# A change to a kernel

A Trainium2 kernel in Tile. Each change is traced through the code before it is run; then its result is given, and at the end why.

## The inputs

From the reference program:

~~~python
D_MODEL = 1024
BATCH = 1
SEQ = 2048
DEPTH = 1
DEC_BATCH = 1
DEC_SEQ = 64
PAST_LEN = 512
CHUNK = 64
D_MIX = D_MODEL
SSM_WIDTH = D_MIX // 2
SSM_GROUP = 16
SSM_GROUPS = SSM_WIDTH // SSM_GROUP
SSM_STATE = 64
SSM_BLOCK = 128
ATTN_WIDTH = D_MIX - SSM_WIDTH
HEAD_DIM = 64
N_HEADS = ATTN_WIDTH // HEAD_DIM
Q_BLOCK = 128
ATTN_SCALE = HEAD_DIM ** -0.5
NORM_EPS = 1e-6
IN_WIDTH = 2 * SSM_WIDTH + 4 * ATTN_WIDTH + N_HEADS
IN_SPLITS = [SSM_WIDTH, 2 * SSM_WIDTH, 2 * SSM_WIDTH + ATTN_WIDTH, 2 * SSM_WIDTH + 2 * ATTN_WIDTH,
             2 * SSM_WIDTH + 3 * ATTN_WIDTH, 2 * SSM_WIDTH + 4 * ATTN_WIDTH]
kernel_name = 'hymba_s5_fox_stream_step'
~~~

The reference program's inputs, by name, type and shape:

~~~text
x_prompt: float32 [1, 2048, 1024]
x_sample: float32 [1, 64, 1024]
cache_k: float32 [1, 1, 512, 8, 64]
cache_v: float32 [1, 1, 512, 8, 64]
cache_logf: float32 [1, 1, 512, 8]
state_ssm_re: float32 [1, 1, 32, 64]
state_ssm_im: float32 [1, 1, 32, 64]
c_prompt: float32 [1, 1024]
c_sample: float32 [1, 1024]
w_ada: float32 [1, 1024, 3072]
b_ada: float32 [1, 3072]
norm_g: float32 [1, 1024]
w_in: float32 [1, 1024, 3080]
b_f: float32 [1, 8]
q_norm_g: float32 [1, 64]
k_norm_g: float32 [1, 64]
ssm_log_dt: float32 [1, 32]
ssm_a_re: float32 [1, 32, 64]
ssm_a_im: float32 [1, 32, 64]
ssm_b_re: float32 [1, 32, 64, 16]
ssm_b_im: float32 [1, 32, 64, 16]
ssm_c_re: float32 [1, 32, 16, 64]
ssm_c_im: float32 [1, 32, 16, 64]
ssm_d: float32 [1, 32, 16]
w_glu: float32 [1, 512, 512]
b_glu: float32 [1, 512]
w_out: float32 [1, 1024, 1024]
~~~

## The kernel

This version passes the check below. Parts that the changes do not touch are left out, as marked.

~~~python
import math
from contextlib import ExitStack
from types import SimpleNamespace
import concourse.bass as bass
import concourse.tile as tile
from concourse import mybir
F32 = mybir.dt.float32
F32R = mybir.dt.float32r
BF16 = mybir.dt.bfloat16
AF = mybir.ActivationFunctionType
ALU = mybir.AluOpType
AX = mybir.AxisListType
PSUM = bass.MemoryType.PSUM
DRAM = bass.MemoryType.DRAM
P = 128
D = 1024
KT = D // P
SEQ = 2048
DEC = 64
NT = SEQ + DEC
PAST = 512
G = 32
NS = 64
PG = 16
SW = 512
H = 8
# ... lines 27 to 29 left out
NEG = -1e30
PI = math.pi
TC = 8
NCH = SEQ // TC
NCS = DEC // TC
# ... lines 35 to 42 stand in the diff
AHEAD = 2000
GATE_AT = 1
SETUP_AT = 3
LOGF_AT = 7
S5_STEPS = 3
# ... lines 48 to 55 left out
R_A1 = (110.25, 200)
R_GLU = (24, 62)
R_CST = (200, 207.75)
class Region:
    def __init__(self, nc, *segs, bufs=1):
        self.nc = nc
        self.segs = []
        self.add(segs)
        self.bufs = bufs
        self.rings = {}
    def add(self, segs):
        self.segs += [[int(1024 * a), int(1024 * b)] for a, b in segs]
    def take(self, n):
        for s in self.segs:
            if s[1] - s[0] >= n:
                s[0] += n
# ... lines 72 to 78 stand in the diff
        if key not in self.rings:
            self.ring(key, -(-n // 32) * 32, bufs or self.bufs)
        size, i, slots, made = self.rings[key]
        self.rings[key][1] += 1
        assert n <= size
        at = slots[i % len(slots)]
        if (at, n, dtype) not in made:
            made[at, n, dtype] = self.nc.alloc_sbuf_tensor_at(
                "%s_%d_%d" % (key, at, len(made)), [P, math.prod(shape[1:])], dtype, offset=SBUF + at).ap()
        return shaped(made[at, n, dtype], shape, dtype)
class Banks:
    def __init__(self, mem, *banks):
        self.banks = [mem[b] for b in banks]
    def tile(self, shape, dtype, name=None, tag=None):
        t = self.hold()
        self.free(t)
        return shaped(t[:, :math.prod(shape[1:])], shape, dtype)
    def hold(self):
        return self.banks.pop(0)
    def free(self, t):
        self.banks.append(t)
# ... lines 100 to 108 left out
def Step(tc, a, o, ctx):
    nc = tc.nc
    V, S, PL, PE = nc.vector, nc.scalar, nc.gpsimd, nc.tensor
    def pool(name, bufs=1, space=None, es=ctx, **kw):
        if space is not None:
            kw["space"] = space
        return es.enter_context(tc.tile_pool(name=name, bufs=bufs, **kw))
    def bc(ap, shape):
        return ap.to_broadcast(shape)
    def padd(out, x, y, op=ALU.add):
        PL.tensor_tensor(out, x, y, op=op)
# ... lines 120 to 125 left out
    k_p = o["k_p"][0, 0].rearrange("t h d -> t (h d)")
    v_p = o["v_p"][0, 0].rearrange("t h d -> t (h d)")
    k_s = o["k_s"][0, 0].rearrange("t h d -> t (h d)")
    v_s = o["v_s"][0, 0].rearrange("t h d -> t (h d)")
    ck = a["cache_k"][0, 0].rearrange("t h d -> t (h d)")
    cv = a["cache_v"][0, 0].rearrange("t h d -> t (h d)")
# ... lines 132 to 136 left out
    dram = pool("dram", 1, DRAM)
    u_d = dram.tile([NT, SW], F32, name="u_d")
    q_d = dram.tile([NT, SW], F32, name="q_d")
    z_d = dram.tile([D, NT], F32, name="z_d")
    ys_d = dram.tile([NT, SW], F32, name="ys_d")
    ma_d = dram.tile([SW, NT], F32, name="ma_d")
# ... lines 143 to 150 stand in the diff
    PL.affine_select(out=ident, in_=ident, compare_op=ALU.not_equal, fill=1.0, base=0,
                     pattern=[[-1, P]], channel_multiplier=1)
    identr = cst.tile([P, P], F32R, name="identr")
    V.tensor_copy(identr, ident)
    identb = cst.tile([P, P], BF16, name="identb")
    V.tensor_copy(identb, ident)
    ones = cst.tile([P, P], F32, name="ones")
    V.memset(ones, 1.0)
    triu = cst.tile([P, P], F32, name="triu")
# ... lines 160 to 177 stand in the diff
                     pattern=[[-1, P]], channel_multiplier=1)
    PL.affine_select(out=rj, in_=rj, compare_op=ALU.not_equal, fill=-1.0, base=-64,
                     pattern=[[-1, P]], channel_multiplier=1)
    kg = cst.tile([P, HD], F32, name="kg")
    qg = cst.tile([P, HD], F32, name="qg")
    bfb = cst.tile([P, H], F32, name="bfb")
    def params():
        nc.sync.dma_start(bfb, a["b_f"][0].partition_broadcast(P))
        nc.sync.dma_start(kg, a["k_norm_g"][0].partition_broadcast(P))
        nc.sync.dma_start(qg, a["q_norm_g"][0].partition_broadcast(P))
        V.tensor_scalar(qg, qg, HD ** -0.5, None, op0=ALU.mult)
    mhalf = cst.tile([P, 1], F32, name="mhalf")
    V.memset(mhalf, -0.5)
    mcol = cst.tile([P, 52], F32, name="mcol")
    gsc = cst.tile([P, KT, 2], F32, name="gsc")
    shf = cst.tile([P, KT, 2], F32, name="shf")
# ... lines 194 to 200 stand in the diff
            V.tensor_copy(hi, x)
        else:
            S.copy(hi, x)
        if el is V:
            V.tensor_tensor(lo, x, hi, op=ALU.subtract)
        else:
            padd(lo, x, hi, ALU.subtract)
# ... lines 208 to 211 left out
    def table(name):
        seen = [i for i in nc.cur_bb.bb.instructions if isinstance(i, mybir.InstActivation) and i.func in old]
# ... lines 214 to 218 left out
    def logexp(out, x, func, **kw):
        tc.add_manual_dep(S.activation(out, x, func, **kw).ins, both[0].name, nosync)
    both = []
    def mm3(ps, ah, al, bh, bl, first, last):
        PE.matmul(ps, ah, bh, start=first, stop=False)
        PE.matmul(ps, ah, bl, start=False, stop=False)
        PE.matmul(ps, al, bh, start=False, stop=last)
# ... lines 226 to 228 left out
        nc, V, S, PL, PE, a = e.nc, e.V, e.S, e.PL, e.PE, e.a
        self.e = e
        self.sb = sb = Region(e.nc, R_S5C)
        self.wp = Region(e.nc, (R_S5K[0], R_S5U[1] - 4), (18, 36), (54, 72), bufs=4)
        self.ps = Banks(e.psum, 5, 6, 7)
        rows = sb.tile([P, P], F32, name="rows")
# ... lines 235 to 242 left out
        pt = self.ps.tile([P, 512], F32, name="pt")
# ... lines 244 to 249 left out
        V.tensor_scalar(sg, th, 0.5, 0.5, op0=ALU.mult, op1=ALU.add)
# ... lines 251 to 263 left out
        nc, V, S, PL, PE = e.nc, e.V, e.S, e.PL, e.PE
        mt = self.mt
        w = self.wp.tile([P, KT, 512], F32, name="wada")
        for k2 in range(2):
# ... lines 268 to 271 left out
        pm = self.ps.tile([P, 512], F32, name="pm")
# ... lines 273 to 279 left out
            pt = self.ps.tile([P, 512], F32, name="pt")
# ... lines 281 to 286 left out
                pt = self.ps.tile([P, 512], F32, name="pt")
                PE.matmul(pt[:32], self.sel[:, s], ms, start=True, stop=True)
                gt = self.sb.tile([1, 512], F32, name="gt", bufs=2)
# ... lines 290 to 299 left out
class InProj:
# ... lines 301 to 307 left out
        self.ps = Banks(e.psum, 2, 3, 4)
# ... lines 309 to 317 left out
        nc, V, S = e.nc, e.V, e.S
        xs = []
        for t0, r, s in self.tiles(g)[i0:i0 + 2]:
# ... lines 321 to 331 left out
        nc, V, S, PL, PE = e.nc, e.V, e.S, e.PL, e.PE
        hi = self.ht.tile([P, KT, 576], F32R, tag="hi", name="hi")
        lo = self.ht.tile([P, KT, 576], F32R, tag="lo", name="lo")
        self.h[g] = (hi, lo)
        ts = self.tiles(g)
# ... lines 337 to 344 left out
                pt = self.pst.tile([P, 2, 256], F32, tag="tr", name="tr")
# ... lines 346 to 357 left out
        hi, lo = [], []
# ... lines 359 to 372 left out
    def natural(self, kind, part, gs, w=None):
        e = self.e
        nc, V, S, PL, PE = e.nc, e.V, e.S, e.PL, e.PE
        base = {"u": 0, "q": 1024, "k": 1536, "v": 2048}[kind] + 256 * part
        f = kind == "u" and part == 0
        wh, wl, n = w or self.weights([base] + ([3072] if f else []), [256] + ([8] if f else []))
        c0 = 256 * part
        for g in gs:
            hi, lo = self.h[g]
            ts = self.tiles(g)
            for i, (t0, r, s) in enumerate(ts):
                pm = self.ps.tile([P, 512], F32, tag="mm", name="mm")
# ... lines 385 to 392 left out
                else:
# ... lines 394 to 396 left out
                    S.activation(t[:r], pm[:r, :256], AF.Square)
                    V.tensor_reduce(ss[:r], tv, axis=AX.X, op=ALU.add)
                    e.rsq(ss[:r], ss[:r], HD)
                    gw = e.qg if kind == "q" else e.kg
                    V.tensor_tensor(tv, pv, e.bc(ss[:r].unsqueeze(2), [r, 4, HD]), op=ALU.mult)
                    V.tensor_tensor(tv, tv, gw[:r].unsqueeze(1).to_broadcast([r, 4, HD]), op=ALU.mult)
# ... lines 403 to 409 stand in the diff
        wh, wl, n = self.weights([base], [256])
        for g in gs:
            hi, lo = self.h[g]
            for c in range(2):
                row = 256 * part + P * c
                for t0, w in ([(0, 512)] if g < 3 else [(0, 288), (288, 288)]):
                    pm = self.ps.tile([P, 512], F32, tag="mm", name="mm")
                    for k in range(KT):
                        cs = slice(c * P, c * P + P)
                        e.mm3(pm[:, :w], wh[k][:, cs], wl[k][:, cs], hi[:, k, t0:t0 + w], lo[:, k, t0:t0 + w],
                              k == 0, k == KT - 1)
                    th = self.ev.tile([P, 512], F32, tag="th", name="th")
                    if e.both:
                        V.tensor_scalar(th[:, :w], pm[:, :w], -40.0, None, op0=ALU.max)
                        e.logexp(th[:, :w], th[:, :w], AF.Exp, scale=-1.0)
                        e.logexp(th[:, :w], th[:, :w], AF.Ln, bias=1.0)
                        e.logexp(th[:, :w], th[:, :w], AF.Exp, scale=-1.0)
                        V.scalar_tensor_tensor(th[:, :w], th[:, :w], 2.0, pm[:, :w], op0=ALU.mult, op1=ALU.mult)
                    else:
# ... lines 429 to 434 stand in the diff
        sb = self.ev
        lf = e.lf
        ab = sb.tile([P, 17, H], F32, tag="lab", name="lab", bufs=1)
        S.activation(ab, lf, AF.Abs)
        e.logexp(ab, ab, AF.Exp, scale=-1.0)
        e.logexp(ab, ab, AF.Ln, bias=1.0)
        V.scalar_tensor_tensor(lf, lf, 0.0, ab, op0=ALU.min, op1=ALU.subtract)
# ... lines 442 to 447 left out
        for src, n, c0 in ((lf, 16, 0), (cl, 5, 16)):
            w = n * H
            sv = src[:, :n].rearrange("p t h -> p (t h)")
            pc = ps.tile([P, 512], F32, name="pc")
            PE.matmul(pc[:, :w], e.triu, sv, start=True, stop=True)
            pt = ps.tile([P, 512], F32, name="pt")
            PE.matmul(pt[:, :w], e.ones, sv, start=True, stop=True)
            off = sb.tile([P, 16, H], F32, tag="off", name="off", bufs=1)
# ... lines 456 to 467 stand in the diff
        self.cp = Region(e.nc, R_S5C)
        self.kp = Region(e.nc, R_S5K, bufs=2)
        self.wk = Region(e.nc, R_S5W, bufs=2)
        self.up = Region(e.nc, R_S5U, R_X, bufs=2)
        self.ps = Banks(e.psum, 5, 6, 7)
    def setup(self):
        e = self.e
        nc, V, S, PL, PE, a = e.nc, e.V, e.S, e.PL, e.PE, e.a
        cp = self.cp
        sb = Region(e.nc, (R_S5K[0], R_S5U[1]))
        def tl(name, shape, p=sb):
            return p.tile([P] + shape, F32, name=name)
        rows = tl("prow", [4, P])
# ... lines 481 to 488 left out
        pt = self.pst.tile([P, 512], F32, tag="tr", name="tr")
# ... lines 490 to 499 left out
        def ts(out, x, s1, s2=None, op0=ALU.mult, op1=ALU.add):
# ... lines 501 to 509 left out
        S.activation(self.r8, lam, AF.Exp, scale=float(TC))
        ang = tl("ang", [G])
        tt(ang, aim, dt, ALU.mult)
        kk = tl("kk", [G])
        ts(kk, ang, 1.0 / (2 * PI))
        ts(kk, kk, 12582912.0, op0=ALU.add)
# ... lines 516 to 536 left out
        hs = tl("hs", [G])
        S.activation(hs, ang, AF.Sin, scale=0.5)
# ... lines 539 to 565 left out
        r0 = (tl("wa", [G]), tl("wb", [G]))
# ... lines 567 to 637 left out
            pt = self.pst.tile([P, 512], F32, tag="tr", name="tr")
# ... lines 639 to 650 left out
        nc, V, S, PL, PE = e.nc, e.V, e.S, e.PL, e.PE
        gs = slice(GS * s, GS * s + GS)
# ... lines 653 to 661 left out
        pt = self.pst.tile([P, 512], F32, tag="tr", name="tr")
# ... lines 663 to 672 left out
        pt = self.pst.tile([P, 512], F32, tag="tr", name="tr")
# ... lines 674 to 676 left out
        kd = wk.tile([P, 2 * TC - 1, PG], F32, tag="kd", name="kd", bufs=1)
# ... lines 678 to 695 left out
        for eng, out, x, y, op in ((V, co, bi, br, ALU.subtract), (PL, si, br, bi, ALU.add)):
            ov = out[:, :, 0:NCH].rearrange("p g (a b) -> p g a b", b=16)
            tmp = wk.tile(sh, F32, tag="tmp", name="tmp", bufs=1)
# ... lines 699 to 723 left out
        nc, V, S, PL, PE = e.nc, e.V, e.S, e.PL, e.PE
# ... lines 725 to 732 left out
            pt = self.pst.tile([P, 512], F32, tag="tr", name="tr")
# ... lines 734 to 768 left out
        V.tensor_tensor(aa, aa, bb, op=ALU.add)
# ... lines 770 to 772 left out
        nc, V, S, PL, PE = e.nc, e.V, e.S, e.PL, e.PE
# ... lines 774 to 797 left out
    def final(self):
        e = self.e
        nc, V, S, PL, PE = e.nc, e.V, e.S, e.PL, e.PE
# ... lines 801 to 804 left out
        pt = self.pst.tile([P, 512], F32, tag="tr", name="tr")
        PE.matmul(pt[:2 * G, :P], ab[:, 0], e.ident, start=True, stop=False)
        PE.matmul(pt[:2 * G, :P], ab[:, 1], e.rj, start=False, stop=True)
        xo = self.cp.tile([P, P], F32, tag="xo", name="xo", bufs=1)
        V.tensor_copy(xo[:2 * G], pt[:2 * G, :P])
        for s, n in enumerate("ps"):
            nc.sync.dma_start(e.o["re_" + n].rearrange("l b g n -> (l b g) n"), xo[G * s:G * s + G, 0:64])
            nc.sync.dma_start(e.o["im_" + n].rearrange("l b g n -> (l b g) n"), xo[G * s:G * s + G, 64:128])
# ... lines 813 to 896 stand in the diff
        if qt < 4:
            nc.sync.dma_start(qn, e.q_d[512 * qt:512 * qt + 512, c].rearrange("(t p) c -> p t c", p=P))
# ... lines 899 to 949 stand in the diff
        lead = None
        for j, (dst, lhs, rhs) in enumerate(ops):
            with ExitStack() as c:
                if lead is not None:
                    c.enter_context(e.tc.issue_after(lead.ins))
                    c.enter_context(e.tc.high_priority(offset=AHEAD))
                x = e.PE.matmul(dst, lhs, rhs, start=first and j < 2, stop=last and j >= n - 2, skip_group_check=True)
            lead = lead or x
    def attend(self, hp, qt, pieces, q):
# ... lines 959 to 1022 stand in the diff
        e.logexp(w[:, :n], pt[:, :n], AF.Ln, scale=2.0)
        e.logexp(w[:, :n], w[:, :n], AF.Exp, scale=-1.0)
# ... lines 1025 to 1036 stand in the diff
            hp, qt = order[i]
            for kd in kinds(qt):
                if (hp, kd) not in kv:
                    last = max(j for j, t in enumerate(order) if t[0] == hp and kd in kinds(t[1]))
                    kv[hp, kd] = yield from self.keys(hp, kd, last)
            first[i] = [kv[hp, kd] for kd in kinds(qt)], (yield from self.queries(hp, qt, i))
# ... lines 1043 to 1056 stand in the diff
                a = operands(i + 1) if i + 1 < len(order) else iter(())
                n = na[i + 1] if i + 1 < len(order) else 0
                d = b = 0
                for wait in guard(i):
                    yield wait
                    b += not wait
                    while not wait and d < n * b / nb[i]:
                        wait = next(a, None)
                        d += not wait
# ... lines 1066 to 1110 stand in the diff
                    count -= 1
            next(main, None)
            self.cur = i + 1
        for _ in ahead:
            pass
class Glu:
# ... lines 1117 to 1121 left out
    def steps(self):
        e = self.e
        nc, V, S, PL, PE = e.nc, e.V, e.S, e.PL, e.PE
# ... lines 1125 to 1127 left out
        for k in range(0, 4, 2):
            st = wk.tile([P, 2, SW], F32, tag="yn", name="wgs", bufs=1)
            nc.sync.dma_start(st, e.w_glu[P * k:P * k + 256].rearrange("(k p) c -> p k c", p=P))
            e.split(st, wh[:, k:k + 2], wl[:, k:k + 2])
        for t0, w in self.groups:
            ts = [(i, min(P, w - P * i)) for i in range((w + P - 1) // P)]
# ... lines 1134 to 1141 left out
                pt = self.pst.tile([P, 2, 256], F32, tag="tr", name="gtr")
# ... lines 1143 to 1153 left out
            for j in range(2):
# ... lines 1155 to 1158 left out
                bank = self.pst.hold()
                pg = shaped(bank, [P, 2, 256], F32)
                for c in range(2):
                    cs = slice((2 * j + c) * P, (2 * j + c + 1) * P)
                    for k in range(4):
                        _, yh, yl = yt[k // 2]
# ... lines 1165 to 1171 left out
                e.logexp(xw, xw, AF.Ln, bias=1.0)
                e.logexp(xw, xw, AF.Exp, scale=-1.0)
                e.pmul(xw, xw, yt[j][0][:, :, :w])
                e.pmul(xw, xw, z[:, :, :w])
                nc.sync.dma_start(e.ms_d[256 * j:256 * j + 256, t0:t0 + w].rearrange("(k p) t -> p k t", p=P), xw)
                yield
class Out:
# ... lines 1179 to 1185 stand in the diff
        e = self.e
        for k in range(KT):
            for n in range(2):
                h, l = (self.mem[0].tile([P, 512], F32R, name="o%s%d%d" % (x, k, n)) for x in "hl")
                st = self.mem[0].tile([P, 512], F32, name="ost", bufs=3)
                e.nc.sync.dma_start(st, e.w_out[P * k:P * k + P, 512 * n:512 * n + 512])
                e.split(st, h, l, eh=e.V)
                self.oh[k, n] = h, l
                yield
    def steps(self, tiles):
        e = self.e
        nc, V, S, PL, PE = e.nc, e.V, e.S, e.PL, e.PE
        wk = self.mem[1]
        for i in tiles:
            t0, r, s = (P * i, P, 0) if i < 16 else (SEQ, DEC, 1)
# ... lines 1201 to 1226 left out
def body(tc, a, o):
    with ExitStack() as top:
        e = Step(tc, a, o, top)
        ip = InProj(e)
        s5 = S5(e)
        ip.pst = s5.pst = Banks(e.psum, 0, 1)
# ... lines 1233 to 1241 left out
        kc = {}
        done = [0]
# ... lines 1244 to 1257 left out
        for half in ((0, 1), (2, 3)):
# ... lines 1259 to 1266 left out
            for part in range(10):
# ... lines 1268 to 1270 left out
                if not half[0] and part == SETUP_AT:
                    s5.setup()
                    kc.update({0: s5.consts(0), 1: s5.consts(1)})
                if half[0] and part == LOGF_AT:
                    while done[0] <= NSET:
                        s5_step()
# ... lines 1277 to 1291 stand in the diff
        "c_sample", "w_ada", "b_ada", "norm_g", "w_in", "b_f", "q_norm_g", "k_norm_g", "ssm_log_dt", "ssm_a_re",
        "ssm_a_im", "ssm_b_re", "ssm_b_im", "ssm_c_re", "ssm_c_im", "ssm_d", "w_glu", "b_glu", "w_out"]
_OUTS = [("y_p", (1, SEQ, D)), ("y_s", (1, DEC, D)), ("k_p", (1, 1, SEQ, H, HD)), ("v_p", (1, 1, SEQ, H, HD)),
         ("lf_p", (1, 1, SEQ, H)), ("re_p", (1, 1, G, NS)), ("im_p", (1, 1, G, NS)), ("k_s", (1, 1, DEC, H, HD)),
         ("v_s", (1, 1, DEC, H, HD)), ("lf_s", (1, 1, DEC, H)), ("re_s", (1, 1, G, NS)), ("im_s", (1, 1, G, NS))]
# ... lines 1297 to 1306 left out
    for i, (name, shape) in enumerate(_OUTS):
# ... lines 1308 to 1312 left out
~~~

## The check

Each version is built for the chip and then run in the instruction-level simulator with its race detector on. The run must end, and the outputs must be finite and agree with the reference within bounds. A version can fail by a data race, a semaphore race, a deadlock, NaN or inf, wrong values, a read of memory that it has not written, or a refusal by the build. The simulator fills memory that was never written with NaN and refuses most reads of bytes that still belong to an earlier tile. Tile gives a tile its slot at its first write; tiles of one tag take their slots in the order in which the code first writes them, while other ready work may be reordered; a deadlock over slots is found when the kernel is built.

## Change 1, to the kernel above

~~~diff
--- before.py
+++ after.py
@@ -35,8 +35,7 @@
 GS = 2
 NSET = G // GS
 SBUF = 16512
-BUFS = dict(kn=2, kx=2, qn=2, q1=1, q2=2, sa=4, s1=5, s2=4, kw=8, ks=28, vt=8, p=9)
-LEAD = 60
+LEAD = 25
 PVG = 2
 DIV = 2
 GL = 16
@@ -72,7 +71,7 @@
                 return s[0] - n
         raise ValueError("region too small for %d bytes: %s" % (n, self.segs))
     def ring(self, tag, size, bufs):
-        self.rings[tag] = [size, 0, [self.take(size) for _ in range(bufs)], {}]
+        self.rings.setdefault(tag, [size, 0, [], {}])[2].extend(self.take(size) for _ in range(bufs))
     def tile(self, shape, dtype, name=None, tag=None, bufs=None):
         n = math.prod(shape[1:]) * (2 if dtype == BF16 else 4)
         key = tag or name
@@ -143,8 +142,10 @@
     ms_d = dram.tile([SW, NT], F32, name="ms_d")
     gt_d = dram.tile([2, D], F32, name="gt_d")
     kd_d = dram.tile([NSET, 32 * GS * (2 * TC - 1), PG], F32, name="kd_d")
+    cb_d = dram.tile([H, 21 * P], F32, name="cb_d")
     cst = Region(nc, R_CST)
-    psum = [pool("bank%d" % i, 1, PSUM).tile([P, 512], F32, name="bank%d" % i) for i in range(8)]
+    twin = [pool("twin%d" % i, 1, PSUM).tile([P, 1024], F32, name="twin%d" % i) for i in range(4)]
+    psum = [twin[i // 2][:, 512 * (i % 2):512 * (i % 2) + 512] for i in range(8)]
     tmp = Region(nc, (0, 2))
     ident = cst.tile([P, P], F32, name="ident")
     PL.memset(ident, 0.0)
@@ -160,18 +161,22 @@
     PL.memset(triu, 1.0)
     PL.affine_select(out=triu, in_=triu, compare_op=ALU.is_ge, fill=0.0, base=0,
                      pattern=[[1, P]], channel_multiplier=-1)
-    mskf = tmp.tile([P, P], F32, name="mskf")
-    V.memset(mskf, 0.0)
-    PL.affine_select(out=mskf, in_=mskf, compare_op=ALU.is_ge, fill=NEG, base=0,
-                     pattern=[[-1, P]], channel_multiplier=1)
-    m_qk = cst.tile([P, P], BF16, name="m_qk")
-    V.tensor_copy(m_qk, mskf)
-    mskt = tmp.tile([P, P], F32, name="mskt")
-    V.memset(mskt, 0.0)
-    PL.affine_select(out=mskt, in_=mskt, compare_op=ALU.is_ge, fill=NEG, base=0,
-                     pattern=[[1, P]], channel_multiplier=-1)
-    m_kq = cst.tile([P, P], BF16, name="m_kq")
-    V.tensor_copy(m_kq, mskt)
+    swap = tmp.tile([P, P], F32, name="swap")
+    PL.memset(swap, 0.0)
+    for base in (64, -64):
+        PL.affine_select(out=swap, in_=swap, compare_op=ALU.not_equal, fill=1.0, base=base,
+                         pattern=[[-1, P]], channel_multiplier=1)
+    idb = [identb, cst.tile([P, P], BF16, name="identw")]
+    V.tensor_copy(idb[1], swap)
+    m_qk, m_kq = ([cst.tile([P, P], BF16, name="%s%d" % (x, i)) for i in range(2)] for x in ("m_qk", "m_kq"))
+    for sign, m in ((1, m_qk), (-1, m_kq)):
+        for base in (0, 64, -64):
+            x = tmp.tile([P, P], F32, name="msk")
+            V.memset(x, 0.0)
+            PL.affine_select(out=x, in_=x, compare_op=ALU.is_ge, fill=NEG, base=sign * base,
+                             pattern=[[-sign, P]], channel_multiplier=sign)
+            r = slice(0, 64) if base == 64 else slice(64, P) if base else slice(0, P)
+            V.tensor_copy(m[int(base != 0)][r], x[r])
     rj = cst.tile([P, P], F32, name="rj")
     PL.memset(rj, 0.0)
     PL.affine_select(out=rj, in_=rj, compare_op=ALU.not_equal, fill=1.0, base=64,
@@ -194,7 +199,7 @@
     hbg = cst.tile([P, 4], F32, name="hbg")
     lf = cst.tile([P, 17, H], F32, name="lf")
     V.memset(lf, 0.0)
-    cn = cst.tile([P, 21, H, 4], F32R, name="cn")
+    cm = cst.tile([P, H, 21], F32, name="cm")
     def split(x, hi, lo, eh=None, el=None):
         eh = eh or S
         if eh is V:
@@ -403,7 +408,7 @@
                 out_p, out_s = {"u": (e.u_d[:SEQ], e.u_d[SEQ:]), "q": (e.q_d[:SEQ], e.q_d[SEQ:]),
                                 "k": (e.k_p, e.k_s), "v": (e.v_p, e.v_s)}[kind]
                 nc.sync.dma_start(out_p[t0:t0 + r, c0:c0 + 256] if s == 0 else out_s[:, c0:c0 + 256], t[:r])
-    def gates(self, part, gs):
+    def gates(self, part, gs, between=None):
         e = self.e
         nc, V, S, PL, PE = e.nc, e.V, e.S, e.PL, e.PE
         base = (512 if part < 2 else 2560) + 256 * (part % 2)
@@ -429,6 +434,8 @@
                         S.activation(th[:, :w], pm[:, :w], AF.Tanh, scale=0.5)
                         V.scalar_tensor_tensor(th[:, :w], th[:, :w], 1.0, pm[:, :w], op0=ALU.add, op1=ALU.mult)
                     nc.sync.dma_start(e.z_d[row:row + P, 512 * g + t0:512 * g + t0 + w], th[:, :w])
+                    if between:
+                        between()
     def logf(self, ps):
         e = self.e
         nc, V, S, PL, PE = e.nc, e.V, e.S, e.PL, e.PE
@@ -456,12 +463,8 @@
             V.memset(off[:, 0], 0.0)
             for t in range(1, n):
                 V.tensor_tensor(off[:, t], off[:, t - 1], pt[:, (t - 1) * H:t * H], op=ALU.add)
-            cm = sb.tile([P, 16, H], F32, tag="lab", name="cm", bufs=1)
-            V.scalar_tensor_tensor(cm[:, :n], off[:, :n], -1.0, pc[:, :w].rearrange("p (t h) -> p t h", h=H),
-                                   op0=ALU.mult, op1=ALU.subtract)
-            V.tensor_copy(e.cn[:, c0:c0 + n, :, 0], e.bc(e.ones[:, 0:1].unsqueeze(2), [P, n, H]))
-            V.tensor_copy(e.cn[:, c0:c0 + n, :, 1], cm[:, :n])
-            V.tensor_tensor(e.cn[:, c0:c0 + n, :, 2], cm[:, :n], e.cn[:, c0:c0 + n, :, 1], op=ALU.subtract)
+            V.scalar_tensor_tensor(e.cm.rearrange("p h t -> p t h")[:, c0:c0 + n], off[:, :n], -1.0,
+                                   pc[:, :w].rearrange("p (t h) -> p t h", h=H), op0=ALU.mult, op1=ALU.subtract)
 class S5:
     def __init__(self, e):
         self.e = e
@@ -813,84 +816,112 @@
 class Attn:
     def __init__(self, e):
         self.e = e
-        self.mem = Region(e.nc, R_A1, (R_GLU[1], R_A1[0]), (0, R_GLU[0]), bufs=2)
-        for tag, kb in (("kn", 2), ("kx", 4.125), ("qn", 2), ("q1", 4.125), ("q2", 2.125), ("sa", 2), ("s1", 2),
-                        ("s2", 2), ("kw", 0.25), ("ks", 2), ("vt", 2)):
-            self.mem.ring(tag, int(1024 * kb), BUFS[tag])
-        self.taken, self.until, self.cur = {}, {}, 0
-        self.pst, self.pst_, self.po = (Banks(e.psum, *b) for b in ((5, 6, 0, 7, 1), (2, 3), (4,)))
-        V = e.V
-        qc = self.mem.tile([P, 4], F32, name="qc", bufs=1)
-        V.memset(qc, 1.0)
-        V.memset(qc[:, 0:1], 0.0)
-        self.qc = self.mem.tile([P, 4], F32R, name="qcr", bufs=1)
-        V.tensor_copy(self.qc, qc)
-    def claim(self, pool, shape, tag, bufs, last, dtype=F32R):
+        self.mem = mem = Region(e.nc, R_A1, (R_GLU[1], R_A1[0]), (0, R_GLU[0]), bufs=2)
+        mem.ring("kn", 2048, 2)
+        mem.ring("qn", 2048, 2)
+        self.kb = mem.tile([P, 20 * P + DEC], F32R, name="kb", bufs=1)
+        self.mq = [mem.tile([P, 4, 73], F32R, name="mq%d" % hp, bufs=1) for hp in range(4)]
+        for tag, kb, n in (("qs", 2, 6), ("sm", 2, 3), ("pb", 1, 2), ("kw", 0.25, 4), ("vn", 0.5, 2), ("cw", 0.5, 2),
+                           ("cb", 4, 3), ("vt", 2, 2), ("ks", 2, 13), ("cb", 4, 3), ("vt", 2, 5), ("ks", 2, 5),
+                           ("p", 4, 5), ("acc", 4, 2)):
+            mem.ring(tag, int(1024 * kb), n)
+        self.taken, self.until, self.cur, self.seen = {}, {}, 0, 0
+        self.given = []
+        self.pst, self.po = (Banks(e.psum, *b) for b in ((4, 5, 6), (7,)))
+        self.st = 0
+    def bias(self):
+        e = self.e
+        nc, V, S, PE = e.nc, e.V, e.S, e.PE
+        zero = self.mem.tile([P, 512], F32, tag="kn", name="zero")
+        V.memset(zero, 0.0)
+        one = self.mem.tile([P, 8], F32, tag="cw", name="one")
+        V.memset(one, 1.0)
+        at = self.mem.rings["ks"][2]
+        tmp = Region(e.nc, (at[0] / 1024, at[0] / 1024 + 20))
+        cx = tmp.tile([P, 21, P], F32R, name="cx")
+        for t in range(0, 21, 4):
+            n = min(4, 21 - t)
+            V.tensor_copy(cx[:, t:t + n], zero.rearrange("p (t c) -> p t c", c=P)[:, :n])
+        ct = tmp.tile([P, 2, P], F32, name="ct")
+        cf = e.cm.rearrange("p h t -> p (h t)")
+        pt = self.pst.tile([P, 512], F32, tag="tr", name="tr")
+        PE.transpose(pt[:, :P], cf[:, :P], e.ident)
+        PE.transpose(pt[:21 * H - P, P:2 * P], cf[:, P:], e.ident)
+        V.tensor_copy(ct[:, 0], pt[:, :P])
+        V.tensor_copy(ct[:21 * H - P, 1], pt[:21 * H - P, P:2 * P])
+        rows = e.cb_d.rearrange("h (t p) -> (h t) p", p=P)
+        nc.sync.dma_start(rows[:P], ct[:, 0])
+        nc.sync.dma_start(rows[P:], ct[:21 * H - P, 1])
+        for h in range(2):
+            V.tensor_copy(cx[:, :, 64 * h], e.bc(one[:, 0:1], [P, 21]))
+            c = e.cm.rearrange("p (a b) t -> p t a b", b=2)[:, :, :, h]
+            hi, lo = (cx[:, :, 64 * h + 1:64 * h + 9].rearrange("p t (a b) -> p t a b", b=2)[:, :, :, i] for i in range(2))
+            V.tensor_copy(hi, c)
+            V.tensor_tensor(lo, c, hi, op=ALU.subtract)
+        for t in range(0, 21, 4):
+            n = min(4, 21 - t)
+            pt = self.pst.tile([P, 512], F32R, tag="tr", name="trr")
+            for i in range(n):
+                PE.transpose(pt[:, i * P:i * P + P], cx[:, t + i], e.identr)
+            w = min(512, 20 * P + DEC - t * P)
+            S.copy(self.kb[:, t * P:t * P + w], pt[:, :w])
+        for hp, m in enumerate(self.mq):
+            V.tensor_copy(m, zero[:, :292].rearrange("p (t c) -> p t c", t=4))
+            for h in range(2):
+                V.tensor_copy(m[:, :, 64 * h + 2 * hp + 1:64 * h + 2 * hp + 3], one.rearrange("p (t c) -> p t c", t=4))
+        for _ in range(3):
+            V.tensor_copy(self.mem.tile([P, 512], F32R, tag="sm", name="sm"), zero)
+    def claim(self, shape, tag, last, dtype=F32R):
+        bufs = len(self.mem.rings[tag][2])
         n = self.taken.get(tag, 0)
-        while self.until.get((tag, n % bufs), -1) >= self.cur:
+        while self.until.get((tag, n % bufs), -1) >= (self.seen if tag[0] == "c" else self.cur):
             yield True
         self.taken[tag] = n + 1
         self.until[tag, n % bufs] = last
-        return pool.tile(shape, dtype, name=tag, bufs=bufs)
+        return self.mem.tile(shape, dtype, tag=tag, name=tag)
     def slots(self, tag):
         n, _, at, _ = self.mem.rings[tag]
         return [(o / 1024, (o + n) / 1024) for o in at]
-    def unused(self, tag, per):
-        at = self.slots(tag)
-        used = {(3 * per + i) % len(at) for i in range(per)}
-        return [x for i, x in enumerate(at) if i not in used]
-    def tp(self, src, rows, cols, nt, dst, eng):
-        e = self.e
-        pt = self.pst.tile([P, 512], F32R, tag="tr", name="trr")
+    def spare(self, *tags):
+        new = [x for tag in tags for i, x in enumerate(self.slots(tag))
+               if self.until[tag, i] < (self.seen if tag[0] == "c" else self.cur) and x not in self.given]
+        self.given += new
+        return new
+    def turned(self, x, nt, rows, hi, lo):
+        e = self.e
+        pt = self.pst.tile([P, 512], F32, tag="tr", name="tr")
         for t in range(nt):
-            e.PE.transpose(pt[:cols, t * P:t * P + rows], src(t), e.identr[:rows, :rows])
+            e.PE.transpose(pt[:, t * P:t * P + rows], x[:rows, t], e.ident[:rows, :rows])
         w = (nt - 1) * P + rows
-        if eng is e.S:
-            e.S.copy(dst[:cols, :w], pt[:cols, :w])
-        else:
-            e.V.tensor_copy(dst[:cols, :w], pt[:cols, :w])
+        e.S.copy(hi[:, :w], pt[:, :w])
+        e.V.tensor_tensor(lo[:, :w], pt[:, :w], hi[:, :w], op=ALU.subtract)
     def keys(self, hp, kind, last):
         e = self.e
         nc, V, S, PL = e.nc, e.V, e.S, e.PL
         c = slice(hp * P, hp * P + P)
-        nt, rows = (1, DEC) if kind == "n" else (4, P)
+        new = kind == "n"
+        nt, rows = (1, DEC) if new else (4, P)
+        w = nt * rows
+        t0 = 20 if new else 16 if kind == "c" else 4 * kind
         kn = self.mem.tile([P, 4, P], F32, tag="kn", name="kn")
-        if kind == "n":
-            vt = yield from self.claim(self.mem, [P, 1, P], "vn", 2, last, F32)
-        else:
-            vt = yield from self.claim(self.mem, [P, 4, P], "vt", BUFS["vt"], last, F32)
-        if kind == "n":
+        vt = yield from self.claim([P, nt, P], "vn" if new else "vt", last, F32)
+        if new:
             nc.sync.dma_start(kn[:rows, 0], e.k_s[:, c])
             nc.sync.dma_start(vt[:rows, 0], e.v_s[:, c])
-            t0 = 20
         else:
-            kd, vd, t0 = (e.ck, e.cv, 16) if kind == "c" else (e.k_p, e.v_p, 4 * kind)
-            r0 = 0 if kind == "c" else 512 * kind
+            kd, vd, r0 = (e.ck, e.cv, 0) if kind == "c" else (e.k_p, e.v_p, 512 * kind)
             nc.sync.dma_start(kn, kd[r0:r0 + 512, c].rearrange("(t p) c -> p t c", p=P))
             nc.sync.dma_start(vt, vd[r0:r0 + 512, c].rearrange("(t p) c -> p t c", p=P))
-        kx = self.mem.tile([P, 4, 2, 132], F32R, tag="kx", name="kx")
-        kv = kn[:rows, :nt].rearrange("p t (h d) -> p t h d", h=2)
-        V.tensor_copy(kx[:rows, :nt, :, 64:128], kv)
-        e.padd(kx[:rows, :nt, :, 0:64], kv, kx[:rows, :nt, :, 64:128], ALU.subtract)
-        V.tensor_copy(kx[:rows, :nt, :, 128:131], e.cn[:rows, t0:t0 + nt, 2 * hp:2 * hp + 2, 0:3])
-        res = []
-        for h in range(2):
-            kk = []
-            for _ in range(2):
-                if kind == "n":
-                    kk.append((yield from self.claim(self.mem, [P, 64], "kw", BUFS["kw"], last)))
-                else:
-                    kk.append((yield from self.claim(self.mem, [P, 512], "ks", BUFS["ks"], last)))
-            k1, k2 = kk
-            self.tp(lambda t: kx[:rows, t, h, 0:128], rows, P, nt, k1, S)
-            yield
-            self.tp(lambda t: kx[:rows, t, h, 64:131], rows, 67, nt, k2, S)
-            yield
-            res.append((k1, k2))
-        return res, vt, nt, rows, kind
+        cb = yield from self.claim([P, 2, w], "cw" if new else "cb", last, F32)
+        nc.sync.dma_start(cb, e.cb_d[2 * hp:2 * hp + 2, t0 * P:t0 * P + w].partition_broadcast(P))
+        hi = yield from self.claim([P, w], "kw" if new else "ks", last)
+        lo = yield from self.claim([P, w], "kw" if new else "ks", last)
+        self.turned(kn, nt, rows, hi, lo)
+        yield
+        return hi, lo, vt, cb, self.kb[:, t0 * P:], nt, rows, kind
     def queries(self, hp, qt, i):
         e = self.e
-        nc, V, S, PL, PE = e.nc, e.V, e.S, e.PL, e.PE
+        nc = e.nc
         c = slice(hp * P, hp * P + P)
         nt = 4 if qt < 4 else 1
         qn = self.mem.tile([P, 4, P], F32, tag="qn", name="qn")
@@ -899,51 +930,42 @@
         else:
             nc.sync.dma_start(qn[:64, 0], e.q_d[SEQ:NT, c])
             nc.sync.dma_start(qn[64:128, 0], e.q_d[SEQ:NT, c])
-        q1 = self.mem.tile([P, 4, 2, 132], F32R, tag="q1", name="q1", bufs=1)
-        q2 = self.mem.tile([P, 4, 2, 68], F32R, tag="q2", name="q2")
-        qv = qn[:, :nt].rearrange("p t (h d) -> p t h d", h=2)
-        V.tensor_copy(q1[:, :nt, :, 0:64], qv)
-        V.tensor_copy(q1[:, :nt, :, 64:128], qv)
-        V.tensor_copy(q1[:, :nt, :, 128:131], self.qc[:, 0:3].unsqueeze(1).unsqueeze(1).to_broadcast([P, nt, 2, 3]))
-        e.padd(q2[:, :nt, :, 0:64], qv, q1[:, :nt, :, 0:64], ALU.subtract)
-        V.tensor_copy(q2[:, :nt, :, 65:67], self.qc[:, 1:3].unsqueeze(1).unsqueeze(1).to_broadcast([P, nt, 2, 2]))
-        out = []
-        for h in range(2):
-            s1 = yield from self.claim(self.mem, [P, 512], "s1", BUFS["s1"], i)
-            sa = self.mem.tile([P, 512], F32R, tag="sa", name="sa", bufs=4)
-            self.tp(lambda t: q1[:, t, h, 0:128], P, P, nt, s1, S)
-            yield
-            self.tp(lambda t: q1[:, t, h, 64:131], P, 67, nt, sa, S)
-            yield
-            out.append((s1, sa))
-        return out, q2
+        hi = yield from self.claim([P, 512], "qs", i)
+        lo = yield from self.claim([P, 512], "qs", i)
+        self.turned(qn, nt, P, hi, lo)
+        yield
+        return hi, lo
     def maxima(self, hp, qt, i, pieces, q):
         e = self.e
         nc, V, S, PL, PE = e.nc, e.V, e.S, e.PL, e.PE
         nt = 4 if qt < 4 else 1
-        q1, q2 = q
         pm = self.mem.tile([P, 4, 2, 4], F32, tag="pm", name="pm")
-        out = []
+        for t in range(nt):
+            ts = slice(t * P, t * P + P)
+            for pi, (kh, kl, vt, cb, kb, kt, rows, kind) in enumerate(pieces):
+                n = (t + 1) * P if kind == qt else (kt - 1) * P + rows
+                ps = [self.pst.tile([P, 512], F32, tag="ap", name="ap") for _ in range(2)]
+                ops = [(ps[h][:, :n], q[0][64 * h:64 * h + 64, ts], kh[64 * h:64 * h + 64, :n]) for h in range(2)]
+                if kind == qt or kind == "n":
+                    w = min(n, rows)
+                    ops += [(ps[h][:, n - w:n], e.idb[m][64 * h:64 * h + 64], e.m_qk[m][64 * h:64 * h + 64, :w])
+                            for m in range(2) for h in range(2)]
+                self.pairs(ops, True, True)
+                for h in range(2):
+                    b = self.mem.tile([P, 512], BF16, tag="pb", name="pb")
+                    V.tensor_tensor_reduce(b[:, :n], ps[h][:, :n], cb[:, h, :n], 1.0, NEG, ALU.add, ALU.max,
+                                           accum_out=pm[:, t, h, pi:pi + 1])
+                yield
+        m = self.mq[hp]
         for h in range(2):
-            s1, sa = q1[h]
-            for t in range(nt):
-                for pi, (ks, vt, kt, rows, kind) in enumerate(pieces):
-                    diag = kind == qt or kind == "n"
-                    n = (t + 1) * P if kind == qt else (kt - 1) * P + rows
-                    ps = self.pst.tile([P, 512], F32, tag="ap", name="ap")
-                    PE.matmul(ps[:, :n], sa[:67, t * P:t * P + P], ks[h][1][:67, :n], start=True, stop=not diag)
-                    if diag:
-                        w = min(n, P) if kind == qt else rows
-                        PE.matmul(ps[:, n - w:n], e.identb, e.m_qk[:, :w], start=False, stop=True)
-                    V.tensor_reduce(pm[:, t, h, pi:pi + 1], ps[:, :n], axis=AX.X, op=ALU.max)
-                    yield
-        V.tensor_reduce(q2[:, :nt, :, 64], pm[:, :nt, :, :len(pieces)], axis=AX.X, op=ALU.max, negate=True)
-        for h in range(2):
-            s2 = yield from self.claim(self.mem, [P, 512], "s2", BUFS["s2"], i)
-            self.tp(lambda t: q2[:, t, h, 0:67], P, 67, nt, s2, S)
-            yield
-            out.append((q1[h][0], s2))
-        return out
+            V.tensor_reduce(m[:, :nt, 64 * h], pm[:, :nt, h, :len(pieces)], axis=AX.X, op=ALU.max, negate=True)
+        sm = yield from self.claim([P, 512], "sm", i)
+        pt = self.pst.tile([P, 512], F32R, tag="tr", name="trr")
+        for t in range(nt):
+            PE.transpose(pt[:73, t * P:t * P + P], m[:, t], e.identr)
+        S.copy(sm[:73, :nt * P], pt[:73, :nt * P])
+        yield
+        return q[0], q[1], sm
     def pairs(self, ops, first, last):
         e = self.e
         n = len(ops)
@@ -959,64 +981,63 @@
         e = self.e
         nc, V, S, PL, PE = e.nc, e.V, e.S, e.PL, e.PE
         nq = 512 if qt < 4 else P
+        qh, ql, sm = q
         po = self.po.tile([P, 512], F32, tag="o", name="o")
         z = self.mem.tile([P, 512], F32, tag="z", name="z")
         nz = nq if qt < 4 else DEC
         nc.sync.dma_start(z[:, :nz], e.z_d[512 + P * hp:640 + P * hp, 512 * qt:512 * qt + nz])
-        blocks = []
-        for ks, vt, kt, rows, kind in pieces:
-            for t in range(kt):
-                blocks.append((ks, vt, t, rows, kind))
+        blocks = [(piece, t) for piece in pieces for t in range(piece[5])]
         nb = len(blocks)
-        acc = [[None, None], [None, None]]
+        acc = [None, None]
         sums = []
         group, opened = [], False
-        for i, (ks, vt, t, rows, kind) in enumerate(blocks):
+        for i, ((kh, kl, vt, cb, kb, kt, rows, kind), t) in enumerate(blocks):
             diag = kind == qt or kind == "n"
             c0 = t * P if kind == qt else 0
             n = nq - c0
             kc = slice(t * P, t * P + rows)
-            ptl = []
-            for h in range(2):
-                ps = self.pst_.tile([P, 512], F32, tag="st", name="st")
-                PE.matmul(ps[:rows, :n], ks[h][0][:, kc], q[h][0][:, c0:nq], start=True, stop=False)
-                PE.matmul(ps[:rows, :n], ks[h][1][:67, kc], q[h][1][:67, c0:nq], start=False, stop=not diag)
-                if diag:
-                    PE.matmul(ps[:rows, :P], e.identb[:rows, :rows], e.m_kq[:rows], start=False, stop=True)
-                p = self.mem.tile([P, 512], F32, tag="p", name="p", bufs=BUFS["p"])
-                e.logexp(p[:rows, :n], ps[:rows, :n], AF.Exp)
-                ptl.append(p)
-                whole = not c0 and rows == P
-                j = 0 if not whole or i % DIV == 0 or (i == nb - 1 and acc[h][1] is None) else 1
-                if i == 0:
-                    acc[h][0] = p
-                elif j == 1 and acc[h][1] is None:
-                    acc[h][1] = p
+            ps = self.twin()
+            ops = []
+            for a, b in ((kb, sm), (kh, qh), (kl, qh), (kh, ql)):
+                for h in range(2):
+                    hs = slice(64 * h, 64 * h + 64)
+                    ops.append((ps[:rows, h, :n], a[hs, kc], b[hs, c0:nq]))
+            if diag:
+                ops += [(ps[:rows, h, :P], e.idb[m][64 * h:64 * h + 64, :rows], e.m_kq[m][64 * h:64 * h + 64])
+                        for m in range(2) for h in range(2)]
+            self.pairs(ops, True, True)
+            p = self.mem.tile([P, 2, 512], F32, tag="p", name="p")
+            e.logexp(p[:rows, :, :n], ps[:rows, :, :n], AF.Exp)
+            whole = not c0 and rows == P
+            j = 0 if not whole or i % DIV == 0 or (i == nb - 1 and acc[1] is None) else 1
+            if i == 0:
+                acc[0] = p
+            elif j == 1 and acc[1] is None:
+                acc[1] = p
+            else:
+                x = acc[j]
+                if i < 5 and not any(x is y for y in sums):
+                    y = self.mem.tile([P, 2, 512], F32, tag="acc", name="acc")
+                    sums.append(y)
+                    if not whole:
+                        V.tensor_copy(y[:, :, :nq], x[:, :, :nq])
+                        x = y
+                    acc[j] = y
                 else:
-                    x = acc[h][j]
-                    if i < 5 and not any(x is y for y in sums):
-                        y = self.mem.tile([P, 512], F32, name="acc%d" % j)
-                        sums.append(y)
-                        if not whole:
-                            V.tensor_copy(y[:, :nq], x[:, :nq])
-                            x = y
-                        acc[h][j] = y
-                    else:
-                        y = x
-                    (V if j == 0 else PL).tensor_tensor(y[:rows, c0:nq], x[:rows, c0:nq], p[:rows, :n], op=ALU.add)
-            group.append((i, vt, t, rows, c0, n, ptl))
+                    y = x
+                (V if j == 0 else PL).tensor_tensor(y[:rows, :, c0:nq], x[:rows, :, c0:nq], p[:rows, :, :n], op=ALU.add)
+            group.append((vt, t, rows, c0, n, p))
             if len(group) == PVG or i == nb - 1:
-                order = group if not qt and group[0][0] == 0 else group[::-1]
-                self.pairs([(po[64 * h:64 * h + 64, gc:nq], gv[:gr, gt, 64 * h:64 * h + 64], gp[h][:gr, :gn])
-                            for gi, gv, gt, gr, gc, gn, gp in order for h in (1, 0)], not opened, i == nb - 1)
+                order = group if not qt and i < PVG else group[::-1]
+                self.pairs([(po[64 * h:64 * h + 64, gc:nq], gv[:gr, gt, 64 * h:64 * h + 64], gp[:gr, h, :gn])
+                            for gv, gt, gr, gc, gn, gp in order for h in (1, 0)], not opened, i == nb - 1)
                 opened = True
                 group = []
             yield
-        pt = self.pst_.tile([P, 512], F32, tag="st", name="sum")
-        for h in range(2):
-            if acc[h][1] is not None:
-                PL.tensor_tensor(acc[h][0][:, :nq], acc[h][0][:, :nq], acc[h][1][:, :nq], op=ALU.add)
-        self.pairs([(pt[64 * h:64 * h + 64, :nq], e.ones[:, :64], acc[h][0][:, :nq]) for h in (1, 0)], True, True)
+        pt = self.twin()[:, 0]
+        if acc[1] is not None:
+            PL.tensor_tensor(acc[0][:, :, :nq], acc[0][:, :, :nq], acc[1][:, :, :nq], op=ALU.add)
+        self.pairs([(pt[64 * h:64 * h + 64, :nq], e.ones[:, :64], acc[0][:, h, :nq]) for h in (1, 0)], True, True)
         n = nq if qt < 4 else DEC
         cols = slice(512 * qt, 512 * qt + n)
         w = self.mem.tile([P, 512], F32, tag="w", name="w")
@@ -1025,12 +1046,16 @@
         V.tensor_tensor(z[:, :n], po[:, :n], z[:, :n], op=ALU.mult)
         e.pmul(w[:, :n], w[:, :n], z[:, :n])
         nc.sync.dma_start(e.ma_d[P * hp:P * hp + P, cols], w[:, :n])
-    def run(self, glu, out):
-        order = []
+    def twin(self):
+        self.st ^= 1
+        return self.e.twin[self.st].rearrange("p (h q) -> p h q", h=2)
+    def start(self):
+        self.order = order = []
         for hp in range(4):
             qts = [4, 0, 1, 2, 3]
             order += [(hp, qt) for qt in (qts if hp % 2 == 0 else qts[:1] + qts[:0:-1])]
-        kv, ready, first = {}, {}, {}
+        kv, first = {}, {}
+        self.ready = ready = {}
         def kinds(qt):
             return ["c", "n"] if qt == 4 else list(range(qt + 1))
         def operands(i):
@@ -1043,14 +1068,15 @@
         def guard(i):
             pieces, q = first[i]
             ready[i] = pieces, (yield from self.maxima(*order[i], i, pieces, q))
+            self.seen = i + 1
         na, nb, seen = [], [], set()
         for hp, qt in order:
             new = [kd for kd in kinds(qt) if (hp, kd) not in seen]
             seen.update((hp, kd) for kd in new)
-            na.append(4 * len(new) + 4)
-            nb.append((8 * (qt + 1) if qt < 4 else 4) + 2)
-        total = [4 * qt + 4 if qt < 4 else 5 for _, qt in order]
-        steps = sum(na) + sum(nb)
+            na.append(len(new) + 1)
+            nb.append((4 * (qt + 1) if qt < 4 else 2) + 1)
+        self.total = [4 * qt + 4 if qt < 4 else 5 for _, qt in order]
+        self.steps = sum(na) + sum(nb)
         def preps():
             yield from operands(0)
             for i in range(len(order)):
@@ -1066,45 +1092,43 @@
                         if not wait:
                             yield
                 yield from a
-        gen = preps()
-        done = blk = count = 0
-        def advance(n):
-            nonlocal done
-            while done < n:
-                if next(gen, None):
-                    break
-                done += 1
+        self.gen = preps()
+        self.done = 0
+    def advance(self, n):
+        while self.done < n:
+            if next(self.gen, None):
+                break
+            self.done += 1
+    def run(self, glu, out):
+        order, total = self.order, self.total
+        blk = count = 0
         glu.pst = self.pst
         ahead = glu.steps()
         over = False
         per = glu.nsteps / (sum(total[:GL]) - 8)
         for i, (hp, qt) in enumerate(order):
-            while i not in ready:
-                assert not next(gen, None)
-                done += 1
+            while i not in self.ready:
+                assert not next(self.gen, None)
+                self.done += 1
             if i == GL:
                 for _ in ahead:
                     pass
-                out.mem[0].add([R_GLU] + self.unused("ks", 20) + self.unused("vt", 5))
+                out.mem[0].add([R_GLU] + self.spare("ks", "vt", "cb") + self.slots("kn"))
                 ahead = out.weights()
                 per = 1
                 count = 0
-            if i == GL:
-                out.mem[0].add(self.slots("kn") + self.slots("kx"))
-            if i >= 18 and not over and next(gen, "end") == "end":
+            if i >= 18 and not over and next(self.gen, "end") == "end":
                 for _ in ahead:
                     pass
-                last = [self.mem.rings["ks"][2][(self.taken["ks"] - n) % BUFS["ks"]] for n in range(8, 0, -1)]
-                out.mem[1].add(self.slots("qn") + self.slots("q1") + self.slots("q2") + self.slots("sa")
-                          + [(o / 1024, o / 1024 + 2) for o in last])
+                out.mem[1].add(self.slots("qn") + self.spare("ks", "vt", "cb", "qs", "sm"))
                 ahead = out.steps(range(15, 11, -1))
                 per = 1
                 over = True
-            main = self.attend(hp, qt, *ready[i])
+            main = self.attend(hp, qt, *self.ready[i])
             for b in range(total[i]):
                 next(main)
                 blk += 1
-                advance(LEAD + (steps - LEAD) * blk / sum(total))
+                self.advance(LEAD + (self.steps - LEAD) * blk / sum(total))
                 count += per
                 while count >= 1:
                     next(ahead, None)
@@ -1179,7 +1203,7 @@
     def __init__(self, e):
         self.e = e
         self.mem = [Region(e.nc), Region(e.nc)]
-        self.ps = Banks(e.psum, 5, 6, 0, 7, 1)
+        self.ps = Banks(e.psum, 4, 5, 6)
         self.oh = {}
         self.gate = {}
     def weights(self):
@@ -1277,15 +1301,20 @@
                     s5.final()
                     e.both.append(e.table("natural_log_exp_and_others"))
                     ip.logf(s5.ps)
+                    at = Attn(e)
+                    at.bias()
+                    at.start()
                 if part < 6:
                     ip.natural("kvq"[part // 2], part % 2, half)
                 else:
-                    ip.gates(part - 6, half)
+                    ip.gates(part - 6, half, (lambda: at.advance(at.done + 2)) if half[0] and part > LOGF_AT else None)
                 if half[0]:
                     for _ in range(S5_STEPS):
                         s5_step()
         out = Out(e)
-        Attn(e).run(Glu(e), out)
+        at.run(Glu(e), out)
+        for b in (0, 1, 2, 3, 7):
+            out.ps.free(e.psum[b])
         for _ in out.steps([16] + list(range(11, -1, -1))):
             pass
 _INS = ["x_prompt", "x_sample", "cache_k", "cache_v", "cache_logf", "state_ssm_re", "state_ssm_im", "c_prompt",
~~~

### Trace

1. Hunks in order.
- `BUFS` goes and `LEAD` becomes 25. `ring` may now extend a tag.
- PSUM becomes four `twin` tiles of two banks, with `psum[i]` as halves. `cb_d` is new DRAM.
- Masks gain a swapped identity and a second copy. `cn` becomes `cm` [P,H,21].
- `gates` gains a `between` callback, and `logf` writes `cm`.
- `Attn` gets new rings, `kb`, `mq`, `bias`, `claim` with `seen`, `spare` and `turned`. Keys are stacked by head pair, `maxima` uses `tensor_tensor_reduce`, and `attend` uses two-bank scores.
- `run` is split into `start`, `advance` and `run`. Out banks become 4, 5, 6, and `Attn` starts inside the projection loop.

2. Do the masks still give causality? For `swap`, base 64 hits `i = p+64` and base -64 hits `i = p-64`. With h=0, `idb[0][0:64]` writes output rows 0..63 and `idb[1][0:64]` writes rows 64..127. The latter uses `m_qk[1][0:64]`, whose select is 64+r-k>=0, so k<=r+64. For rows 64.. base -64 gives k<=r-64. `m_kq` has the signs flipped: -64-r+q>=0 means key r+64<=q. For kind "n", rows=64: h=1, m=0 takes identity rows 64.. at columns 0..63, all zero, and m=1 supplies the ones. Each row is added once.

3. Constant region: `cn` took 2688 bytes. `cm` takes 672, `identw` 256, and the masks grow by 512. The total shrinks. `tmp` holds `swap` and one `msk` ring slot, 1 KiB in all.

4. Row tiles and banks. The Trainium skill's PSUM page says TensorE writes from different row tiles into one bank collide. In `maxima`, `ps` is two successive `pst.tile` calls, for example banks 4 and 5. Head 0 (rows 0..63) writes only `ps[0]` and head 1 only `ps[1]`, masks included. In `attend`, `ps[:rows, h, :n]` puts head h in its own bank of the twin. If Glu holds one of 4, 5, 6, the two left still alternate. PV and sum matmuls split by output column half, as before. Within one `pairs` call, no two row tiles share a bank.

5. `start=first and j < 2`: ops 0 and 1 are h=0 and h=1, the first in each bank, and cover the full `:n`. Later ones accumulate. For PV with qt=0 the first group is flushed at i=1 (<PVG), so block 0 (full width) opens the bank. Other qt have full-width first pairs. The group's columns all get a start over their quadrants.

6. Is `kb` against `sm` right, and fully written? `cx` is zeroed for all 21 tiles. Column 64h is one, and columns 64h+1..64h+8 hold hi and lo for four head pairs. The transpose puts these on rows 64h... The copy runs t=0,4,..,20, the last with w=min(512,64)=64. `mq[hp]` has ones at 64h+2hp+1 and +2, which are hi and lo of head 2hp+h. `m[:, :nt, 64*h]` gets the negated maximum. `S.copy(sm[:73...])` leaves rows 73..127 alone, while `attend` reads rows 64..127. Are these NaN? `for _ in range(3)` copies zero into all three `sm` slots, and three tiles advance the ring back to slot 0. Closed.

7. `cb_d`: `cf[:, :128]` and `[:, 128:168]` are transposed to 128 and 40 rows in (h t) order, and stored by `rows[:P]` and `rows[P:]`, 168 rows in all. `cm` columns 0..15 and 16..20 are both written by `logf`. Reads use `t0 * P`, ending at 2560+64.

8. The scratch `tmp` in `bias` sits on `ks` slots 0 onward for 20 KiB. R_A1 usage before `ks`: kn 4, qn 4, kb 10.25, mq 4.625, qs 12, sm 6, pb 2, kw 1, vn 1, cw 1, cb 12, vt 4 = 61.875 KiB. Then `ks` 13*2=26 gives 87.875 of 89.75, so the slots are contiguous. `cx`+`ct` need 11776 bytes. The second batch (cb 12, vt 10, ks 10, four `p` 16 = 48) fits 48.25. The fifth `p`, `acc` 8, `z` and `w` 8 take 20 of 24.

9. `one` takes a `cw` slot without `claim`, so ring index and claim index differ by one. Does that let a live slot be overwritten? Both rotate mod 2, so a claim slot maps to one physical slot, shifted. `spare` never asks for `cw`. It stays consistent.

10. Claim waits against `assert not next(self.gen, None)`. `ks`, 18 slots: hp0 takes 10 and hp1's c and first six take 8. Claims 18 and 19 reuse hp0's c (until 0). `vt`, 7 slots: hp1 kind 1 takes slot 0 (until 0), and kind 2 takes slot 1 (until 4), needed at i=6 with cur 6. `cb`, 6 slots with `seen`: hp1 kind 1 takes slot 1 (until 4), claimed during guard(5) where seen=5. hp3 kind 1 is claim 17, slot 5, hp2 kind 0 (until 14), with seen=15. `qs` holds three indices, `sm` three. A forced step finds its slots free.

11. Release at i=16: kinds 0..3 of hp3 are already claimed because `ready[16]` exists. Spare: ks 10 slots 20 KiB, vt 3 slots 6, cb at least 3 slots 12, kn 4, R_GLU 38, together 80. `weights` needs 32 tiles of 2 KiB plus `ost` 6, that is 70. Later at i=18, spare plus qn gives about 34 KiB. The demand of `out.steps` stands in left-out lines, as do its bank holds.

12. Starting attention early: `at.advance` runs only in parts 8 and 9 of the second half, after k, v, q of parts 0..5 are issued, and S5 is drained by `while done[0] <= NSET`. Bank 4 is shared with `ip.ps`, but `between()` is called after `pm` is read into `th`. Whether R_A1 overlaps live InProj memory lies in left-out lines.

13. `attend` sums: i=0 `acc[0]=p`, i=1 `acc[1]=p`, i=2 and 3 allocate `acc` (2 slots), i=4 onward in place. `p` has 5 slots, and p0, p1 are last used as sums at i=2, 3. For qt=0, i=1 is partial, copies `[:, :, :nq]` to a new tile, then adds. For qt=4, block 4 has rows 64 and adds into `y[:64]`. The Exp reads two banks in one instruction, which the Trainium skill's advanced details page allows on TRN2.

14. `tensor_tensor_reduce`: one PSUM input, one SBUF, bf16 output in SBUF, fp32 accumulator. The PSUM page's limit of one PSUM tensor input holds. The Trainium skill does not give this call's form. The max needs only approximate scores, since `attend` subtracts the same stored value everywhere.

15. Weighing: no printed line yields a failure. The riskiest new access is `attend` reading `sm` rows 73..127, closed by the three zero copies into the `sm` ring. The remaining risks are the unseen Out space and banks, and the layout under R_A1. The forecast is a pass.

Verdict before the run: it passes the check (chance of passing: 72 in 100).

### Result

The version read memory that it had not written, or went out of bounds.

~~~text
RuntimeError: Attempt to read data for sbuf tensor lo_55296_1_408 (id: 66) accessed memory that's potentially conflicting with
  - cb_63488_3_8127 (line 85, 
~~~

## Trying a fix

The cut message says that a read of `lo_55296_1_408` met bytes of `cb_63488_3_8127`. Each `lo` is 8*576*4 = 18432 bytes, so this one spans 55296 to 73728. The fourth `cb` slot, first of the second batch, starts at 62 KiB = 63488 and takes 4096. Keys `c`, 0, 1 of `hp` 0 fill the first three; key 2 takes it at about step 17. The new `between` call in `gates` requests up to 24 steps in parts 8 and 9, while later `gates` matmuls still read `lo`. Key 1's third `vt` slot already lies below `R_A1` too. A repair must keep early preparation inside `R_A1` until projection ends. A wait in `claim` covers every claimed tag; a step cap would depend on interleaving.

~~~diff
--- before.py
+++ after.py
@@ -828,4 +828,5 @@
         self.taken, self.until, self.cur, self.seen = {}, {}, 0, 0
         self.given = []
+        self.early = True
         self.pst, self.po = (Banks(e.psum, *b) for b in ((4, 5, 6), (7,)))
         self.st = 0
@@ -875,5 +876,6 @@
         bufs = len(self.mem.rings[tag][2])
         n = self.taken.get(tag, 0)
-        while self.until.get((tag, n % bufs), -1) >= (self.seen if tag[0] == "c" else self.cur):
+        while (self.until.get((tag, n % bufs), -1) >= (self.seen if tag[0] == "c" else self.cur)
+               or (self.early and self.mem.rings[tag][2][n % bufs] < 1024 * R_A1[0])):
             yield True
         self.taken[tag] = n + 1
@@ -1101,4 +1103,5 @@
             self.done += 1
     def run(self, glu, out):
+        self.early = False
         order, total = self.order, self.total
         blk = count = 0
~~~

Key 1 now waits at its `vt` claim, so early work ends after guard 1, at 13 steps, with every claimed slot in `R_A1`. `advance` leaves on that wait, and `run` lifts it after the last `gates` read; index 0 is ready by then and `LEAD` catches up. No space is added. What remains is likely in left-out lines: projection scratch inside `R_A1`, or `Out.steps` needing more than about 34 KiB. A pass is somewhat more likely than not. Chance of passing: 66 in 100.

The patched version passed the check.

The run confirms that holding back slots below `R_A1` ends the conflict; it was in the simulator, not on a chip. The patch cures the fault: the slot is not claimed until the projection's reads are emitted. It gives up part of the overlap, up to 11 of the 24 early steps. `pm` bypasses `claim`, but its 256 bytes fit the 1.875 KiB left in `R_A1`. The `vt` part of the wait was not tested alone. The try's "must keep early preparation inside `R_A1`" is stricter than the rule: an early slot below `R_A1` would also do if the projection no longer uses its bytes.

## Why change 1 failed

The rule comes from the code and the message: a hand-placed slot may not be taken while another tile on those bytes is still to be read. Previously `Attn` was built after the projections, which protected the same region. In program order the DMA into `cb` precedes the later reads, so a chip could multiply by cumulative-gate data (not run).

The trace in hindsight. Step 12 met the place and left it: "Whether R_A1 overlaps live InProj memory lies in left-out lines." The question was too narrow, since the conflict is below `R_A1`. Step 8 had already counted 87.875 of 89.75 KiB and put the second batch in the 48.25 KiB segment, but never gave its slots addresses or asked which are claimed before `run`.

Printed lines pointed there: `hi` and `lo` are 18 KiB each, two groups stay live per half, and the `wp` region of the class that loads `wada` borrows exactly `(18, 36)` and `(54, 72)`. That suggests four tiles over 0 to 72 KiB, though the `ht` region itself is not printed.

No run shows what lived under the third `vt` slot, at 74 KiB; the patched version keeps that slot unclaimed until `run`. Step 10 checked only attention's own lifetimes. Step 15's "no printed line yields a failure" rested on this gap, and its choice of the `sm` rows as the riskiest new access was wrong.

To carry over. When a phase is started inside an earlier one on hand-placed memory, give each ring slot its byte address, count how many are claimed before the earlier phase ends, and compare them with every tile that phase still reads or writes.
